# A change to a kernel

A Trainium2 kernel in Tile for eight cores. Each change is traced through the code before it is run; then its result is given, and at the end why.

## The inputs

From the reference program:

~~~python
D_MODEL = 1024
BATCH = 1
SEQ = 256
DEPTH = 2
D_MIX = D_MODEL
D_CONV = D_MIX // 4
D_POOL = D_MIX // 4
D_ATTN = D_MIX // 2
N_HEADS = 4
HEAD_DIM = D_ATTN // (2 * N_HEADS)
V_DIM = 2 * HEAD_DIM
CONV_WIDTH = 31
POOL_WINDOWS = (2, 4, 8, 16)
N_POOL_GROUPS = len(POOL_WINDOWS)
POOL_GROUP_DIM = D_POOL // N_POOL_GROUPS
D_FF = 256 * ((8 * D_MODEL // 3 + 255) // 256)
D_IN = 2 * D_CONV + D_POOL + 3 * D_ATTN
Q_BLOCK = 128
NORM_EPS = 1e-6
kernel_name = "hybrid_conv_pool_diffattn_encoder"
_drawn_inputs = setup_float32
def setup_float32(seed: int = 0) -> dict:
    key = jax.random.key(0)
    ks = iter(jax.random.split(key, 32))
    def nrm(shape, scale):
        return jax.random.normal(next(ks), shape, jnp.float32) * scale
    def gain(shape):
        return 1.0 + 0.02 * jax.random.normal(next(ks), shape, jnp.float32)
    L = DEPTH
    return {
        "x": nrm((BATCH, SEQ, D_MODEL), 1.0),
        "ffn1_norm": gain((L, D_MODEL)),
        "ffn1_w_gate": nrm((L, D_MODEL, D_FF), D_MODEL ** -0.5),
        "ffn1_w_up": nrm((L, D_MODEL, D_FF), D_MODEL ** -0.5),
        "ffn1_w_down": nrm((L, D_FF, D_MODEL), D_FF ** -0.5),
        "mix_norm": gain((L, D_MODEL)),
        "w_in": nrm((L, D_MODEL, D_IN), D_MODEL ** -0.5),
        "conv_dw": nrm((L, CONV_WIDTH, D_CONV), CONV_WIDTH ** -0.5),
        "conv_dw_bias": nrm((L, D_CONV), 0.02),
        "conv_ln_gain": gain((L, D_CONV)),
        "conv_ln_bias": nrm((L, D_CONV), 0.02),
        "pool_w": nrm((L, N_POOL_GROUPS, POOL_GROUP_DIM, POOL_GROUP_DIM), POOL_GROUP_DIM ** -0.5),
        "pool_scale": 1.0 + 0.1 * jax.random.normal(next(ks), (L, D_POOL), jnp.float32),
        "q_norm": gain((L, HEAD_DIM)),
        "k_norm": gain((L, HEAD_DIM)),
        "lambda_q1": nrm((L, HEAD_DIM), 0.1),
        "lambda_k1": nrm((L, HEAD_DIM), 0.1),
        "lambda_q2": nrm((L, HEAD_DIM), 0.1),
        "lambda_k2": nrm((L, HEAD_DIM), 0.1),
        "attn_subln": gain((L, V_DIM)),
        "w_out": nrm((L, D_MIX, D_MODEL), D_MIX ** -0.5),
        "ffn2_norm": gain((L, D_MODEL)),
        "ffn2_w_gate": nrm((L, D_MODEL, D_FF), D_MODEL ** -0.5),
        "ffn2_w_up": nrm((L, D_MODEL, D_FF), D_MODEL ** -0.5),
        "ffn2_w_down": nrm((L, D_FF, D_MODEL), D_FF ** -0.5),
        "post_norm": gain((L, D_MODEL)),
    }
def setup_float32(seed=0):
    import zlib
    import numpy as np
    out = dict(_drawn_inputs(seed))
    spreads = {}
    factors = {'ffn1_norm': 3.661,
     'conv_dw_bias': 3.641,
     'conv_ln_gain': 6.276,
     'conv_ln_bias': 6.417,
     'q_norm': 4.612,
     'k_norm': 4.516,
     'attn_subln': 4.428,
     'ffn2_norm': 5.508}
    for name, (base, spread) in spreads.items():
        noise = np.random.default_rng([zlib.crc32(name.encode()), seed]).standard_normal(out[name].shape)
        drawn = base * np.exp(spread * noise) if base else spread * noise
        out[name] = __import__('jax').numpy.asarray(drawn.astype(out[name].dtype))
    for name, factor in factors.items():
        out[name] = (out[name] * factor).astype(out[name].dtype)
    return out
def setup_inputs():
    return {k: jnp.asarray(v).astype(jnp.bfloat16) for k, v in setup_float32(0).items()}
~~~

## The kernel

This version passes the check below.

~~~python
import math
import numpy as np
import concourse.bass as bass
from concourse import mybir
AF = mybir.ActivationFunctionType
ALU = mybir.AluOpType
AX = mybir.AxisListType
BF = mybir.dt.bfloat16
FH = mybir.dt.float16
F32 = mybir.dt.float32
F32R = mybir.dt.float32r
A8 = ("core_a", "core_b", "hbm")
G8 = [list(range(8))]
EPS = 1e-6
D = 1024
L = 2
CM = (128, 128, 96)
ZC = 143
ZW = 432
SHW = 284
def input_shard_spec():
    return {
        "ffn1_w_gate": (None, None, A8), "ffn1_w_up": (None, None, A8), "ffn1_w_down": (None, None, A8),
        "ffn2_w_gate": (None, None, A8), "ffn2_w_up": (None, None, A8), "ffn2_w_down": (None, None, A8),
        "mix_norm": (None, A8), "ffn2_norm": (None, A8), "post_norm": (None, A8),
        "conv_dw": (None, None, A8), "conv_dw_bias": (None, A8),
        "conv_ln_gain": (None, A8), "conv_ln_bias": (None, A8),
        "pool_w": (None, ("core_a", "core_b"), None, "hbm"), "pool_scale": (None, A8),
        "w_out": (None, None, A8),
    }
def _tables():
    t = np.arange(256)
    c16 = np.zeros((8, 128, 288), np.float16)
    own = np.zeros((8, 128, 4), np.float32)
    for r in range(8):
        h, half = r // 2, r % 2
        w = (2, 4, 8, 16)[h]
        lo, hi = np.clip(t - w // 2, 0, 256), np.clip(t + w // 2, 0, 256)
        cnt = (hi - lo).astype(np.float32)
        m = ((t[:, None] >= lo[None, :]) & (t[:, None] < hi[None, :])).astype(np.float32)
        m = m / cnt[None, :] - np.eye(256, dtype=np.float32)
        c16[r, :, 0:144] = m[0:128, 0:144]
        c16[r, :, 144:288] = m[128:256, 112:256]
        own[r, :, half] = EPS
        own[r, :, 2] = -128.0 * half
        own[r, :, 3] = 2.0 ** (-2.0 * (h + 1))
    return c16.reshape(8 * 128, 288), own.reshape(8 * 128, 4)
def kernel(tc, ins, outs):
    nc = tc.nc
    ET = mybir.EngineType
    with tc.manual_schedule(engines={ET.PE, ET.DVE, ET.Activation, ET.Pool, ET.SP}):
        _body(tc, nc, ins, outs[0])
def _body(tc, nc, ins, out):
    V, S, T, P, SY = nc.vector, nc.scalar, nc.tensor, nc.gpsimd, nc.sync
    c16_d, own_d = [nc.inline_tensor(a, name=n) for a, n in zip(_tables(), ("tabh", "tabo"))]
    with tc.sbuf_pool(name="cst", bufs=1) as cp, tc.sbuf_pool(name="wk", bufs=2) as wk, \
            tc.sbuf_pool(name="big", bufs=1) as big, \
            tc.psum_pool(name="pa", bufs=3) as pa, tc.psum_pool(name="py", bufs=2) as py, \
            tc.psum_pool(name="pm", bufs=3) as pm:
        xin = cp.tile([128, 2, 1024], BF, name="xin")
        xv = ins["x"][0].rearrange("(t p) d -> p t d", p=128)
        ztab = cp.tile([128, ZW + 32], FH, name="ztab")
        g8 = cp.tile([8, 128], BF, name="g8")
        eye4 = cp.tile([128, 128], F32R, name="eye4")
        eyer = cp.tile([128, 128], F32R, name="eyer")
        idt = cp.tile([128, 128], FH, name="idt")
        identb = cp.tile([128, 128], BF, name="identb")
        SY.dma_start(out=xin[:, 0], in_=xv[:, 0])
        S.dma_start(out=g8[:], in_=ins["ffn1_norm"][0].rearrange("(k p) -> k p", p=128))
        SY.dma_start(out=xin[:, 1], in_=xv[:, 1])
        ident = idt[:]
        pe_pid = T.partition_id()
        warm = cp.tile([128, 512], BF, name="warm")
        V.memset(warm[:], 0.0)
        gr = cp.tile([16, 128], BF, name="gr")
        V.memset(gr[:], 0.0)
        V.memset(ztab[:], 0.0)
        P.memset(identb[:], 1.0)
        P.affine_select(out=identb[:], in_=identb[:], compare_op=ALU.is_equal, fill=0.0, base=0, pattern=[[-1, 128]], channel_multiplier=1)
        nhalf = cp.tile([128, 8], F32, name="nhalf")
        P.memset(nhalf[:], -0.5)
        oner = cp.tile([1, 128], BF, name="oner")
        P.memset(oner[:], 1.0)
        onef = cp.tile([1, 128], F32, name="onef")
        P.memset(onef[:], 1.0)
        onec = cp.tile([128, 2, 2], BF, name="onec")
        P.memset(onec[:], 1.0 / D)
        tl = cp.tile([128, 8], F32, name="tl")
        S.activation(tl[:], nhalf[:], AF.Exp)
        for a, n in ((0, "mix_norm"), (2, "ffn2_norm"), (4, "post_norm"), (11, "attn_subln")):
            P.dma_start(out=gr[a:a + 2], in_=ins[n][:, :])
        def load_gains():
            for a, n in ((7, "q_norm"), (9, "k_norm")):
                P.dma_start(out=gr[a:a + 2].rearrange("l (j d) -> l j d", j=2), in_=ins[n][:, :].unsqueeze(1).to_broadcast([2, 2, 64]))
            P.dma_start(out=gr[13:15, 32:64], in_=ins["pool_scale"][:, :])
        W = {}
        for l in range(L):
            for n in (1, 2):
                W[n, l] = (cp.tile([128, 8, 352], BF, name=f"wg{n}{l}"), cp.tile([128, 8, 352], BF, name=f"wu{n}{l}"),
                           cp.tile([128, 8, 2, 128], BF, name=f"wd{n}{l}"), cp.tile([96, 8, 128], BF, name=f"we{n}{l}"))
            W["m", l] = (cp.tile([128, 8, 512], BF, name=f"wi{l}"), cp.tile([64, 8, 128], BF, name=f"wc{l}"),
                         cp.tile([128, 4, 128], BF, name=f"wa{l}"))
        own = cp.tile([128, 4], F32, name="own")
        chh = cp.tile([128, 288], FH, name="chh")
        dlt = cp.tile([128, 256], F32, name="dlt")
        ali = cp.tile([128, 256], FH, name="ali")
        dwr = cp.tile([62, 4, 32], BF, name="dwr")
        vrow = cp.tile([1, 832], BF, name="vrow")
        pw = cp.tile([64, L, 32], BF, name="pw")
        queue = []
        pids = []
        def pid():
            if not pids:
                pids.append(SY.partition_id())
            return pids[0]
        def later(us, out, in_):
            queue.append((us, out, in_, label[0]))
        label = [None]
        def need(*names):
            while any(q[3] in names for q in queue):
                pump(queue[0][0])
        def pump(us, gate=None):
            while queue and us > queue[0][0] / 2:
                t, o, i, _ = queue.pop(0)
                d = SY.dma_start(out=o, in_=i() if callable(i) else i)
                if gate is not None:
                    tc.add_manual_dep(d.ins, gate.ins.name, mybir.DependencyInfo(mybir.DependencyClass.Sync, mybir.DependencyReason.DATA),
                                      reason="load window")
                    gate = None
                us -= t
        def load_gu(n, l):
            wg, wu, _, _ = W[n, l]
            label[0] = ("gu", n, l)
            gv = ins[f"ffn{n}_w_gate"][l].rearrange("(k p) f -> p k f", p=128)
            uv = ins[f"ffn{n}_w_up"][l].rearrange("(k p) f -> p k f", p=128)
            for k in range(0, 8, 2):
                later(0.546, wg[:, k:k + 2], gv[:, k:k + 2])
                later(0.546, wu[:, k:k + 2], uv[:, k:k + 2])
        def load_d(n, l):
            _, _, wd, we = W[n, l]
            label[0] = ("d", n, l)
            dv = ins[f"ffn{n}_w_down"][l].rearrange("(R q) d -> q R d", q=352)
            v2 = dv[0:256].rearrange("(p c) R d -> p R c d", c=2)
            for j in range(0, 8, 2):
                later(0.397, wd[:, j:j + 2], v2[:, j:j + 2])
            for j in (0, 4):
                later(0.546, we[:, j:j + 4], dv[256:352, j:j + 4])
        def load_in(l, part):
            wi = W["m", l][0]
            label[0] = (part, l)
            src = ins["w_in"][l].rearrange("(k p) f -> p k f", p=128)
            cols = {"k": ((128, 128, lambda: 1280 + pid() // 2 * 128),), "q": ((0, 128, lambda: 768 + pid() // 2 * 128),),
                    "c": ((256, 32, lambda: pid() * 32), (288, 32, lambda: 256 + pid() * 32)),
                    "v": ((320, 128, lambda: 1792 + pid() // 2 * 128),), "p": ((448, 64, lambda: 512 + pid() // 2 * 64),)}[part]
            for o, w, c in cols:
                n = 8 if w == 32 else 4
                for j in range(0, 8, n):
                    later({128: 0.728, 64: 0.364, 32: 0.448}[w], wi[:, j:j + n, o:o + w],
                          lambda j=j, n=n, c=c, w=w: src[:, j:j + n, bass.ds(c(), w)])
        def load_out(l):
            _, wc, wa = W["m", l]
            label[0] = ("o", l)
            wo = ins["w_out"][l]
            later(0.728, wa[:], wo[512:1024].rearrange("(h p) d -> p h d", p=128))
            for j in range(2):
                later(0.36, wc[32 * j:32 * j + 32], wo[256 * j:256 * j + 256].rearrange("(R p) d -> p R d", p=32))
        load_gu(1, 0)
        pump(100)
        pid()
        load_d(1, 0)
        pump(100)
        load_in(0, "k")
        pump(0.5)
        held = list(queue)
        queue.clear()
        label[0] = None
        later(0.01, gr[6:7], lambda: ins["ffn1_norm"][1:2, bass.ds(pid() * 128, 128)])
        later(0.01, own[:], lambda: own_d[bass.ds(pid() * 128, 128), :])
        later(0.02, dwr[:], ins["conv_dw"][:, :, :].rearrange("l t c -> (l t) c").unsqueeze(1).to_broadcast([62, 4, 32]))
        for o, n in ((0, "lambda_q1"), (128, "lambda_k1"), (256, "lambda_q2"), (384, "lambda_k2"), (512, "conv_ln_gain"), (576, "conv_ln_bias"),
                     (768, "conv_dw_bias")):
            w = 128 if o < 512 else 64
            later(0.01, vrow[:, o:o + w], ins[n][:, :].flatten().unsqueeze(0))
        later(0.01, vrow[:, 640:768], ins["post_norm"][1:2, :])
        later(0.02, pw[:], ins["pool_w"][:, 0].rearrange("l c d -> c l d"))
        pump(100)
        queue.extend(held)
        load_in(0, "q")
        load_in(0, "c")
        load_in(0, "v")
        label[0] = ("t", 0)
        later(0.21, chh[:], lambda: c16_d[bass.ds(pid() * 128, 128), :])
        load_in(0, "p")
        load_out(0)
        load_gu(2, 0)
        load_d(2, 0)
        load_gu(1, 1)
        load_d(1, 1)
        for p in "kqcvp":
            load_in(1, p)
        load_out(1)
        load_gu(2, 1)
        load_d(2, 1)
        gf = cp.tile([128, 16], F32, name="gf")
        g25 = cp.tile([128, 8], F32, name="g25")
        gq = cp.tile([128, L], F32, name="gq")
        go = cp.tile([128, L], F32, name="go")
        gp1 = cp.tile([128, 1], F32, name="gp1")
        lam = cp.tile([128, L], F32, name="lam")
        lnh = cp.tile([128, 2, L, 32], F32, name="lnh")
        dwf = cp.tile([128, L, 8], F32, name="dwf")
        wt = cp.tile([128, L, 8, 32], FH, name="wt")
        gpf = cp.tile([128, 128], F32, name="gpf")
        def prep_gains():
            gp_ = pa.tile([128, 16], BF, name="gtp", tag="a")
            T.transpose(gp_[:], gr[:], identb[0:16, 0:16])
            V.tensor_copy(gf[:], gp_[:])
            V.tensor_scalar(g25[:, 0:6], gf[:, 0:6], scalar1=0.25, scalar2=None, op0=ALU.mult)
        def prep_rest():
            V.tensor_scalar(dlt[:], dlt[:], scalar1=own[:, 2:3], scalar2=None, op0=ALU.add)
            V.scalar_tensor_tensor(dlt[:], in0=dlt[:], scalar=-1.0, in1=dlt[:], op0=ALU.mult, op1=ALU.max)
            V.tensor_scalar(ali[:], dlt[:], scalar1=own[:, 3:4], scalar2=None, op0=ALU.mult)
            V.tensor_mul(gp1[:], gf[:, 4:5], gf[:, 6:7])
            V.tensor_scalar(g25[:, 6:7], gp1[:], scalar1=0.25, scalar2=None, op0=ALU.mult)
            V.scalar_tensor_tensor(onec[:, 1, 1:2], in0=gf[:, 4:5], scalar=1.0 / D, in1=gf[:, 4:5], op0=ALU.mult, op1=ALU.mult)
            for l in range(L):
                li = 0.8 - 0.6 * math.exp(-0.3 * l)
                V.scalar_tensor_tensor(gq[:, l:l + 1], in0=gf[:, 7 + l:8 + l], scalar=-0.125, in1=gf[:, 9 + l:10 + l], op0=ALU.mult, op1=ALU.mult)
                V.tensor_scalar(go[:, l:l + 1], gf[:, 11 + l:12 + l], scalar1=1.0 - li, scalar2=None, op0=ALU.mult)
        def prep_conv():
            dps = pa.tile([128, L, 31], F32, name="dps", tag="a")
            T.matmul(dps[:].rearrange("p l t -> p (l t)"), dwr[:].rearrange("p g c -> p (g c)"), identb[0:62, 0:62], start=True, stop=True)
            V.memset(dwf[:], 0.0)
            for g in range(4):
                nj = 8 if g < 3 else 7
                V.tensor_copy(dwf[32 * g:32 * g + 32, :, 0:nj], dps[32 * g:32 * g + 32, :, g:31:4])
            for l in range(L):
                P.tensor_tensor(wt[:, l], dwf[:, l].unsqueeze(2).to_broadcast([128, 8, 32]),
                                ztab[:, ZW:ZW + 32].unsqueeze(1).to_broadcast([128, 8, 32]), op=ALU.mult)
        def prep_lam():
            lp = wk.tile([1, 2, L * 64], F32, name="lp", bufs=1)
            V.tensor_tensor(lp[:], vrow[:, 0:512].rearrange("p (i j c) -> p i j c", i=2, j=2)[:, :, 0], vrow[:, 0:512].rearrange("p (i j c) -> p i j c", i=2, j=2)[:, :, 1], op=ALU.mult)
            ld = wk.tile([1, 2, L], F32, name="ld")
            V.tensor_reduce(ld[:], lp[:].rearrange("p i (l d) -> p i l d", l=L), axis=AX.X, op=ALU.add)
            S.activation(ld[:], ld[:], AF.Exp)
            V.tensor_sub(ld[:, 0], ld[:, 1], ld[:, 0])
            for l in range(L):
                li = 0.8 - 0.6 * math.exp(-0.3 * l)
                V.tensor_scalar(ld[:, 0, l:l + 1], ld[:, 0, l:l + 1], scalar1=-li, scalar2=None, op0=ALU.add)
            return ld
        def prep_lam_bcast(ld):
            bc = pa.tile([128, 258], F32, name="bc", tag="a")
            T.matmul(bc[:, 0:256], oner[:], vrow[:, 512:768], start=True, stop=True)
            T.matmul(bc[:, 256:258], onef[:], ld[:, 0], start=True, stop=True)
            return bc
        def rs_pow(src, name="s", dt=F32):
            n = src.shape[-1]
            s = wk.tile([128, n], dt, name=name)
            P.tensor_tensor(s[:], src, nhalf[:, 0:n], op=ALU.pow)
            return s
        def bcast_s(s, p=None):
            bp = pm.tile([128, 256], F32, name="bp", tag="m") if p is None else p.tile([128, 256], F32, name="bp", tag="a")
            for t in range(2):
                T.matmul(bp[:, 128 * t:128 * t + 128], s[:, t:t + 1].to_broadcast([128, 128]), eyer[:], start=True, stop=True)
            sb = wk.tile([128, 256], F32, name="sb")
            S.activation(sb[:], bp[:], AF.Copy)
            return sb
        def keep_warm(n):
            if not n:
                return
            wp = pm.tile([128, 512], F32, name="wp", tag="m")
            for i in range(n):
                T.matmul(wp[:], warm[:, 0:128], warm[:], start=True, stop=True)
        def cast(cc, i, dst, src):
            inc = cc.remote_dma_broadcast_einops(dst, src, remote_sem=cc.sems[i], repeat="R p f -> S p R f")
            cc.wait_inc(cc.sems[i], inc, acquire=[dst])
        def sum_stats(st, nst):
            ms = wk.tile([128, nst, 2], F32, name="ms", tag=f"ms{nst}")
            V.tensor_reduce(ms[:], st[:].rearrange("p r t n -> p n t r"), axis=AX.X, op=ALU.add)
            return ms
        class Ex:
            def __init__(self, tag, nst):
                self.nst = nst
                self.xT = big.tile([128, 8, 256], FH, name=f"xT{tag}", tag=f"xT{tag % 2}")
                self.st = wk.tile([128, 8, 2, nst], F32, name="st", tag=f"st{nst}")
                self.outs = [self.xT[:, :, 0:128], self.xT[:, :, 128:256], self.st[:]]
            def begin(self, xr, gcol):
                self.xr = xr
                self.xgr = wk.tile([128, 256], F32, name="xgr")
                S.activation(self.xgr[:], xr[:], AF.Copy, scale=gcol)
            def run(self, cc, s0, ys, coef, gccol, win, between=0):
                nst, xr = self.nst, self.xr
                xn = wk.tile([128, 256], F32, name="xn", bufs=3)
                sq = wk.tile([128, 256], BF, name="sq")
                sp = pm.tile([128, 2, nst], F32, name="sp", tag="m")
                for t in range(2):
                    sl = slice(128 * t, 128 * t + 128)
                    pay = wk.tile([128, 128], FH, name="pay", bufs=4)
                    def f_pay():
                        return V.scalar_tensor_tensor(pay[:], in0=ys[t][:], scalar=gccol, in1=self.xgr[:, sl], op0=ALU.mult, op1=ALU.add)
                    def f_xn():
                        V.scalar_tensor_tensor(xn[:, sl], in0=ys[t][:], scalar=coef, in1=xr[:, sl], op0=ALU.mult, op1=ALU.add)
                    if t:
                        f_xn()
                        f_pay()
                    else:
                        pump(between, f_pay())
                        f_xn()
                    cast(cc, s0 + t, self.outs[t], pay[:])
                    S.activation(sq[:, sl], xn[:, sl], AF.Square)
                    g_ = T.matmul(sp[:, t], sq[:, sl], onec[:, nst - 1, 0:nst], start=True, stop=True)
                ss = wk.tile([128, 2, nst], F32, name="ss", tag=f"ss{nst}")
                V.tensor_scalar(ss[:, :, 0], sp[:, :, 0], scalar1=EPS / 8, scalar2=None, op0=ALU.add)
                if nst == 2:
                    V.scalar_tensor_tensor(ss[:, :, 1], in0=ss[:, :, 0], scalar=EPS, in1=sp[:, :, 1], op0=ALU.mult, op1=ALU.add)
                pump(win, g_)
                cast(cc, s0 + 2, self.st[:].rearrange("p r t n -> p r (t n)"), ss[:].rearrange("p t n -> p (t n)"))
                return xn
        def lhs(w, k, c):
            return w[:, k, c:256:2] if c < 2 else w[:, k, 256:352]
        def ffn_core(cc, n, l, xT, hall, scale, first=False, mid=None, final=()):
            wg, wu, wd, we = W[n, l]
            need(("gu", n, l))
            early = n == 1 and l == 1
            gate = [pa.tile([128, 256], F32, name="gate", tag="a")[:] for c in range(3)]
            up = [p.tile([128, 256], F32, name="up", tag=a)[:] for p, a in ((py, "y"), (py, "y"), (pm, "m"))]
            def mm(i, c, k, sl=slice(0, 256)):
                T.matmul((gate, up)[i][c][:CM[c], sl], lhs((wg, wu)[i], k, c), xT[:, k, sl], start=(k == 0), stop=(k == 7))
            H0, H1, FU = slice(0, 128), slice(128, 256), slice(0, 256)
            if first:
                for k in range(4):
                    for c in range(2):
                        for i in range(2):
                            mm(i, c, k)
                sb = scale()
                for i, c in ((0, 0), (1, 0), (0, 1)):
                    for k in range(4, 8):
                        mm(i, c, k)
            else:
                for sl in (H0, H1):
                    for i, c in ((0, 0), (1, 0), (0, 1))[:3 if early else 2]:
                        for k in range(8):
                            if (sl, i, k) == (H1, 1, 4):
                                sb = scale()
                            mm(i, c, k, sl)
                if not early:
                    for k in range(8):
                        mm(0, 1, k)
            for i, c in ((0, 2), (1, 1)):
                for k in range(4 if first and c == 1 else 0, 8):
                    mm(i, c, k)
            for sl in (H0, H1):
                for k in range(8):
                    mm(1, 2, k, sl)
            def z_of(c):
                z = wk.tile([128, 256], F32, name="z", bufs=3)
                V.tensor_tensor(z[:CM[c]], gate[c][:CM[c]], sb[:CM[c]], op=ALU.mult)
                th = wk.tile([128, 256], F32, name="th", bufs=3)
                S.activation(th[:CM[c]], z[:CM[c]], AF.Tanh, scale=0.5)
                return z, th
            def gate_of(c, z, th):
                m = CM[c]
                V.scalar_tensor_tensor(th[:m], in0=th[:m], scalar=1.0, in1=z[:m], op0=ALU.add, op1=ALU.mult)
            def times_sb(c, z):
                zs = wk.tile([128, 256], F32, name="zs", bufs=2)
                P.tensor_tensor(zs[:CM[c]], z[:CM[c]], sb[:CM[c]], op=ALU.mult)
                return zs
            def h_of(c, a, b, sls):
                m = CM[c]
                h = wk.tile([128, 256], FH, name="h", bufs=3)
                hop = [V.tensor_tensor(h[:m, sl], a[:m, sl], b[:m, sl], op=ALU.mult) for sl in sls]
                return h, hop
            def send(i, c, h, sl):
                cast(cc, i, hall[:CM[c], c, :, sl], h[:CM[c], sl])
            z0, t0 = z_of(0)
            uu = wk.tile([128, 256], F32, name="uu")
            V.tensor_tensor(uu[:], up[0], sb[:], op=ALU.mult)
            if not early:
                gate_of(0, z0, t0)
            z1, t1 = z_of(1)
            zs1 = times_sb(1, z1)
            if early:
                gate_of(0, z0, t0)
            h0, _ = h_of(0, t0, uu, (H0, H1))
            send(0, 0, h0, H0)
            send(1, 0, h0, H1)
            z2, t2 = z_of(2)
            zs2 = times_sb(2, z2)
            gate_of(1, zs1, t1)
            h1, _ = h_of(1, t1, up[1], (H0, H1))
            send(2, 1, h1, H0)
            gate_of(2, zs2, t2)
            h2, hop = h_of(2, t2, up[2], (H0, H1))
            send(3, 2, h2, H0)
            send(4, 1, h1, H1)
            send(5, 2, h2, H1)
            pump(2.2 if first else 0.4 + 0.4 * l, hop[1])
            if mid:
                mid()
            keep_warm({(1, 0): 3, (2, 0): 0, (1, 1): 0, (2, 1): 0}[n, l])
            need(("d", n, l))
            ys = [py.tile([128, 128], F32, name=f"y{t}", tag="y") for t in range(2)]
            def down(t, c):
                m = CM[c]
                if len(final) and c == 0:
                    T.matmul(ys[t][:], final[t], eye4[:], start=True, stop=False)
                for R in range(8):
                    a, b = (wd[:, R, c] if c < 2 else we[:, R]), hall[:m, c, R, 128 * t:128 * t + 128]
                    if final:
                        a, b = b, a
                    T.matmul(ys[t][:], a, b, start=(c == 0 and R == 0 and not final), stop=(c == 2 and R == 7))
            for t, c in ((0, 0), (1, 0), (0, 1), (0, 2), (1, 1), (1, 2)):
                down(t, c)
            keep_warm(2)
            return ys
        def hall_tile(n, l):
            hall = big.tile([128, 3, 8, 256], FH, name=f"hall{n}{l}", tag=f"hall{n}")
            return hall, [hall[:CM[c], c, :, 128 * t:128 * t + 128] for t in range(2) for c in range(3)]
        def mixer(l, xT, st, tag, xr):
            wi, wc, wa = W["m", l]
            ex = Ex(tag, 1)
            cpy = big.tile([64, 8, 256], FH, name=f"cpy{l}", tag="cpy")
            att = big.tile([128, 8, 128], FH, name=f"att{l}", tag="att")
            bst = wk.tile([128, 8, 12], F32, name="bst")
            with tc.collective(replica_groups=G8, shared_outs=[bst[:], cpy[0:32], cpy[32:64], att[:]] + ex.outs, sems=7) as cc:
                need(("k", l), ("q", l), ("c", l), ("v", l), ("p", l), ("t", l))
                ps = {i: pa.tile([128, 128], F32, name=f"ps{i}", tag="a") for i in ("k0", "q", "k1")}
                cvp = py.tile([128, 2, 64], F32, name="cvp", tag="y")
                mine = pe_pid % 2
                def proj(dst, o, w, t):
                    for k in range(8):
                        T.matmul(dst, xT[:, k, bass.ds(t * 128, 128)], wi[:, k, o:o + w], start=(k == 0), stop=(k == 7))
                vps, pps = [], []
                def proj_v(t):
                    if l:
                        if not t:
                            vp = py.tile([128, 2, 192], F32, name="vpp", tag="y")
                            vps.extend(vp[:, u, 0:128] for u in range(2))
                            pps.extend(vp[:, u, 128:192] for u in range(2))
                            proj_v.both = vp
                        proj(proj_v.both[:, t], 320, 192, t)
                    else:
                        vps.append((py, pm)[t].tile([128, 128], F32, name="vpp", tag="ym"[t])[:])
                        proj(vps[t], 320, 128, t)
                def scale_v(t):
                    S.activation(vpu[:, t, 0:128], vps[t], AF.Copy, scale=s[:, t:t + 1])
                def proj_p():
                    pp = pm.tile([128, 2, 64], F32, name="pp", tag="m")
                    for t in range(2):
                        pps.append(pp[:, t])
                        proj(pps[t], 448, 64, t)
                def scale_p():
                    for t in range(2):
                        S.activation(vpu[:, t, 128:192], pps[t], AF.Copy, scale=s[:, t:t + 1])
                proj(ps["k0"][:], 128, 128, 0)
                proj(ps["q"][:], 0, 128, mine)
                proj(ps["k1"][:], 128, 128, 1)
                for t in range(2):
                    proj(cvp[:, t], 256, 64, t)
                if l:
                    proj_v(0)
                else:
                    keep_warm(2)
                ms = sum_stats(st, 1)
                s = rs_pow(ms[:, 0])
                qk = {i: wk.tile([128, 128], FH, name=f"qk{i}") for i in ps}
                vpu = wk.tile([128, 2, 192], FH, name="vpu")
                zz = wk.tile([128, 2, 32], FH, name="zz")
                sh = wk.tile([128, 2], F32, name="sh")
                m2 = {i: wk.tile([128, 2], F32, name=f"m2{i}") for i in ps}
                r2 = {}
                sqs = {i: wk.tile([128, 2, 65], F32, name=f"sq{i}") for i in ps}
                ms2 = ms[:, 0].unsqueeze(2).to_broadcast([128, 2, 2])
                def square(i):
                    S.activation(sqs[i][:, :, 0:64], ps[i][:].rearrange("p (a d) -> p a d", a=2), AF.Square, scale=0.125)
                def stat(i):
                    V.tensor_reduce(m2[i][:], sqs[i][:], axis=AX.X, op=ALU.add)
                    r2[i] = rs_pow(m2[i][:], name=f"r2{i}")
                def norm_mul(i):
                    V.tensor_tensor(qk[i][:].rearrange("p (a d) -> p a d", a=2), ps[i][:].rearrange("p (a d) -> p a d", a=2),
                                    r2[i][:].unsqueeze(2).to_broadcast([128, 2, 64]), op=ALU.mult)
                def flip_qk(i):
                    tp = pm.tile([128, 128], FH, name=f"tp{i}", tag="m")
                    T.transpose(tp[:], qk[i][:], ident)
                    return tp
                V.tensor_scalar(sqs["k0"][:, :, 64], ms2[:, 0], scalar1=EPS, scalar2=None, op0=ALU.mult)
                square("k0")
                stat("k0")
                V.tensor_scalar(sqs["q"][:, :, 64], ms2[:, 0], scalar1=own[:, 0:1], scalar2=None, op0=ALU.mult)
                V.tensor_scalar(sqs["k1"][:, :, 64], ms2[:, 1], scalar1=EPS, scalar2=None, op0=ALU.mult)
                V.scalar_tensor_tensor(sqs["q"][:, :, 64], in0=ms2[:, 1], scalar=own[:, 1:2], in1=sqs["q"][:, :, 64], op0=ALU.mult, op1=ALU.add)
                square("q")
                square("k1")
                V.tensor_scalar(sh[:], s[:], scalar1=0.5, scalar2=None, op0=ALU.mult)
                stat("q")
                stat("k1")
                tgs = []
                for t in range(2):
                    tg = wk.tile([128, 32], F32, name="tg")
                    S.activation(tg[:], cvp[:, t, 32:64], AF.Tanh, scale=sh[:, t:t + 1])
                    tgs.append(tg)
                norm_mul("k0")
                norm_mul("q")
                kT = wk.tile([128, 256], FH, name="kT")
                qT = wk.tile([128, 128], FH, name="qT")
                tp = flip_qk("k0")
                S.activation(kT[:, 0:128], tp[:], AF.Copy)
                if l:
                    proj_v(1)
                    scale_v(0)
                tp = flip_qk("q")
                if not l:
                    proj_v(0)
                    scale_v(0)
                for t in range(2):
                    V.scalar_tensor_tensor(tgs[t][:], in0=tgs[t][:], scalar=1.0, in1=cvp[:, t, 0:32], op0=ALU.add, op1=ALU.mult)
                for t in range(2):
                    V.tensor_scalar(zz[:, t], tgs[t][:], scalar1=sh[:, t:t + 1], scalar2=None, op0=ALU.mult)
                norm_mul("k1")
                V.tensor_scalar(qT[:], tp[:], scalar1=gq[:, l:l + 1], scalar2=None, op0=ALU.mult)
                tp = flip_qk("k1")
                S.activation(kT[:, 128:256], tp[:], AF.Copy)
                if l:
                    scale_v(1)
                zs_p = pa.tile([128, SHW], F32, name="zsp", tag="a")
                for g in range(4):
                    for t in range(2):
                        m0 = ZC - 128 * t - 15 + g
                        T.matmul(zs_p[32 * g:32 * g + 32, :], zz[:, t], ztab[:, m0:m0 + SHW], start=(t == 0), stop=(t == 1))
                zsh = wk.tile([128, SHW], FH, name="zsh")
                S.activation(zsh[:], zs_p[:], AF.Copy)
                sc = [pa.tile([128, 256], F32, name="sc", tag="a") for c in range(2)]
                for c in range(2):
                    T.matmul(sc[c][:], qT[64 * c:64 * c + 64, :], kT[64 * c:64 * c + 64, :], start=True, stop=True)
                mn = wk.tile([128, 2], F32, name="mn")
                Z = wk.tile([128, 2], F32, name="Z")
                pT = [wk.tile([128, 2, 128], FH, name=f"pT{c}") for c in range(2)]
                pes = []
                for c in range(2):
                    sb_ = wk.tile([128, 256], F32, name="scb")
                    V.tensor_tensor_reduce(sb_[:], in0=sc[c][:], in1=ali[:], scale=1.0, scalar=3.0e38, op0=ALU.add, op1=ALU.min, accum_out=mn[:, c:c + 1])
                    pe = wk.tile([128, 256], FH, name="pe")
                    S.activation(pe[:], sb_[:], AF.Exp, bias=mn[:, c:c + 1], scale=-1.0, accum_out=Z[:, c:c + 1])
                    pes.append(pe)
                if l:
                    keep_warm(1)
                else:
                    proj_v(1)
                    scale_v(1)
                ct = pa.tile([128, 2, 32], F32, name="ct", tag="a")
                for t in range(2):
                    for j in range(8):
                        T.matmul(ct[:, t], zsh[:, 128 * t + 4 * j:128 * t + 4 * j + 128], wt[:, l, j], start=(j == 0), stop=False)
                    T.matmul(ct[:, t], oner[:], vrow[:, 768 + 32 * l:800 + 32 * l], start=False, stop=True)
                b6 = wk.tile([128, 2, 6], F32, name="b6")
                g_ = V.bn_stats(b6[:, 0], ct[:, 0])
                V.bn_stats(b6[:, 1], ct[:, 1])
                pump(2.0 if l else 3.3, g_)
                cast(cc, 0, bst[:], b6[:].rearrange("p t s -> p (t s)"))
                for c in range(2):
                    pt_p = pm.tile([128, 2, 128], FH, name="ptp", tag="m")
                    for j in range(2):
                        T.transpose(pt_p[:, j], pes[c][:, 128 * j:128 * j + 128], ident)
                    V.tensor_copy(pT[c][:], pt_p[:])
                if l:
                    keep_warm(2)
                else:
                    proj_p()
                scale_p()
                O = [py.tile([128, 128], F32, name="O", tag="y") for c in range(2)]
                def attend(c):
                    for j in range(2):
                        T.matmul(O[c][:], pT[c][:, j], vpu[:, j, 0:128], start=(j == 0), stop=(j == 1))
                attend(0)
                attend(1)
                dp = pm.tile([64, 256], F32, name="dp", tag="m")
                for o, j, t, a, z in ((0, 0, 0, True, True), (112, 112, 0, True, False), (112, 144, 1, False, True), (144, 176, 1, True, True)):
                    n = 32 if o == 112 else 112
                    T.matmul(dp[:, o:o + n], vpu[:, t, 128:192], chh[:, j:j + n], start=a, stop=z)
                dT = wk.tile([64, 256], FH, name="dT")
                S.activation(dT[:], dp[:], AF.Copy)
                ex.begin(xr, gf[:, 2 + l:3 + l])
                rz = wk.tile([128, 2], F32, name="rz")
                V.reciprocal(rz[:], Z[:])
                mv = wk.tile([128, 2, 2], F32, name="mv")
                bv = bst[:].rearrange("p r (t s) -> p r t s", t=2)
                for t in range(2):
                    V.bn_aggr(mv[:, t], bv[:, :, t])
                V.tensor_scalar(mv[:, :, 1], mv[:, :, 1], scalar1=EPS, scalar2=None, op0=ALU.add)
                rc = rs_pow(mv[:, :, 1], name="rc")
                o1 = wk.tile([128, 128], F32, name="o1")
                V.tensor_scalar(o1[:], O[0][:], scalar1=rz[:, 0:1], scalar2=None, op0=ALU.mult)
                V.tensor_mul(rz[:, 1:2], rz[:, 1:2], lam[:, l:l + 1])
                cpl = wk.tile([64, 256], FH, name="cpl")
                keep_warm(2)
                yp = pm.tile([64, 256], F32, name="yp", tag="m")
                T.matmul(yp[32:64, :], pw[:, l], dT[:], start=True, stop=True)
                S.activation(cpl[32:64, :], yp[32:64, :], AF.Copy, scale=gf[32:64, 13 + l:14 + l])
                keep_warm(4)
                V.scalar_tensor_tensor(o1[:], in0=O[1][:], scalar=rz[:, 1:2], in1=o1[:], op0=ALU.mult, op1=ALU.add)
                osq = wk.tile([128, 128], F32, name="osq")
                om = wk.tile([128, 1], F32, name="om")
                V.tensor_tensor_reduce(osq[:], in0=o1[:], in1=o1[:], scale=1.0 / 128, scalar=EPS, op0=ALU.mult, op1=ALU.add, accum_out=om[:])
                ro = rs_pow(om[:], name="ro")
                cast(cc, 1, cpy[32:64], cpl[32:64, :])
                cn = wk.tile([128, 2, 32], F32, name="cn")
                for t in range(2):
                    V.tensor_scalar(cn[:, t], ct[:, t], scalar1=mv[:, t, 0:1], scalar2=rc[:, t:t + 1], op0=ALU.subtract, op1=ALU.mult)
                V.tensor_tensor(cn[:], cn[:], lnh[:, 0, l].unsqueeze(1).to_broadcast([128, 2, 32]), op=ALU.mult)
                on = wk.tile([128, 128], FH, name="on")
                V.tensor_scalar(on[:], o1[:], scalar1=ro[:], scalar2=None, op0=ALU.mult)
                oT_p = pm.tile([128, 128], FH, name="oTp", tag="m")
                T.transpose(oT_p[:], on[:], ident)
                V.tensor_tensor(cn[:], cn[:], lnh[:, 1, l].unsqueeze(1).to_broadcast([128, 2, 32]), op=ALU.add)
                cth = wk.tile([128, 2, 32], F32, name="cth")
                S.activation(cth[:], cn[:], AF.Tanh)
                oT = wk.tile([128, 128], FH, name="oT")
                V.tensor_scalar(oT[:], oT_p[:], scalar1=go[:, l:l + 1], scalar2=None, op0=ALU.mult)
                cast(cc, 2, att[:], oT[:])
                cy = wk.tile([128, 2, 32], FH, name="cy")
                V.scalar_tensor_tensor(cy[:], in0=cth[:], scalar=1.0, in1=cn[:], op0=ALU.add, op1=ALU.mult)
                keep_warm(2)
                cT_p = pm.tile([32, 256], FH, name="cTp", tag="m")
                for t in range(2):
                    T.transpose(cT_p[:, 128 * t:128 * t + 128], cy[:, t], ident)
                pump(1.7, S.activation(cpl[0:32, :], cT_p[:], AF.Copy))
                cast(cc, 3, cpy[0:32], cpl[0:32, :])
                need(("o", l))
                keep_warm(3)
                ys = [py.tile([128, 128], F32, name=f"yw{t}", tag="y") for t in range(2)]
                for t in range(2):
                    for h in range(4):
                        T.matmul(ys[t][:], wa[:, h], att[:, 2 * h + t, :], start=(h == 0), stop=False)
                for t in range(2):
                    for R in range(8):
                        T.matmul(ys[t][:], wc[:, R], cpy[:, R, 128 * t:128 * t + 128], start=False, stop=(R == 7))
                keep_warm(2)
                xn = ex.run(cc, 4, ys, 1.0, gf[:, 2 + l:3 + l], 100 if l else 4.8)
            return ex, xn
        P.tensor_copy(eyer[:], identb[:])
        P.tensor_scalar(eye4[:], identb[:], scalar1=4.0, scalar2=None, op0=ALU.mult)
        P.tensor_copy(idt[:], identb[:])
        P.tensor_copy(ztab[:, ZC:ZC + 128], identb[:])
        for g in range(4):
            gs = slice(32 * g, 32 * g + 32)
            P.tensor_copy(ztab[gs, ZW:ZW + 32], identb[gs, gs])
        load_gains()
        P.iota(dlt[:], [[1, 256]], base=0, channel_multiplier=-1, allow_small_or_imprecise_dtypes=True)
        wp = pm.tile([128, 512], F32, name="wp", tag="m")
        for i in range(3):
            T.matmul(wp[:], warm[:, 0:128], warm[:], start=True, stop=True)
        g10p = pm.tile([128, 8], BF, name="g10p", tag="m")
        T.transpose(g10p[:], g8[:], identb[0:8, 0:8])
        g10 = cp.tile([128, 8], F32, name="g10")
        V.tensor_copy(g10[:], g10p[:])
        ms0 = wk.tile([128, 2], F32, name="ms0")
        def sum0(t):
            junk = wk.tile([128, 1024], BF, name="junk", bufs=1)
            S.activation(junk[:], xin[:, t], AF.Square, accum_out=ms0[:, t:t + 1])
        sum0(0)
        xT = big.tile([128, 8, 256], FH, name="xTs", tag="xT0")
        xps = []
        def flip(k, t):
            T.transpose(xps[k][:, 128 * t:128 * t + 128], xin[:, t, 128 * k:128 * k + 128], identb[:])
        for k in range(6):
            xps.append((pa, py, pm)[k % 3].tile([128, 256], BF, name="xp", tag="aym"[k % 3]))
            flip(k, 0)
        for k in range(8):
            if k > 5:
                xps.append((pa, py)[k - 6].tile([128, 256], BF, name="xp", tag="ay"[k - 6]))
                flip(k, 0)
            flip(k, 1)
            if k in (2, 5):
                S.activation(xT[:, k], xps[k][:], AF.Copy, scale=g10[:, k:k + 1])
            else:
                V.tensor_scalar(xT[:, k], xps[k][:], scalar1=g10[:, k:k + 1], scalar2=None, op0=ALU.mult)
            if k == 5:
                sum0(1)
        v0 = wk.tile([128, 2], F32, name="v0")
        V.tensor_scalar(v0[:], ms0[:], scalar1=1.0 / D, scalar2=EPS, op0=ALU.mult, op1=ALU.add)
        s0 = rs_pow(v0[:], name="s0", dt=F32R)
        xr = wk.tile([128, 256], F32, name="xr0")
        ld = []
        def start_residual():
            prep_gains()
            xop = pa.tile([128, 256], BF, name="xop", tag="a")
            for t in range(2):
                T.transpose(xop[:, 128 * t:128 * t + 128], xin[:, t, bass.ds(pe_pid * 128, 128)], identb[:])
            V.tensor_copy(xr[:], xop[:])
            prep_conv()
            prep_rest()
            ld.append(prep_lam())
        def rstd_of(st):
            return lambda: bcast_s(rs_pow(sum_stats(st, 1)[:, 0], name="sr", dt=F32R))
        tag = 1
        scale = lambda: bcast_s(s0)
        for l in range(L):
            hall, ho = hall_tile(1, l)
            ex = Ex(tag, 1)
            tag += 1
            with tc.collective(replica_groups=G8, shared_outs=ho + ex.outs, sems=9) as cc:
                ys = ffn_core(cc, 1, l, xT, hall, scale, first=(l == 0), mid=post_residual if l else start_residual)
                ex.begin(xr, gf[:, l:l + 1])
                xr = ex.run(cc, 6, ys, 0.25, g25[:, l:l + 1], 4.7 if l else 6.7, between=0.7 * l)
            if l == 0:
                bc = prep_lam_bcast(ld[0])
                V.tensor_copy(lam[:], bc[:, 256:258])
                V.tensor_scalar(lnh[:].rearrange("p a l c -> p (a l c)"), bc[:, 0:128], scalar1=0.5, scalar2=None, op0=ALU.mult)
                V.tensor_scalar(gpf[:], bc[:, 128:256], scalar1=0.25, scalar2=None, op0=ALU.mult)
            ex, xr = mixer(l, ex.xT, ex.st, tag, xr)
            tag += 1
            xT = ex.xT
            scale = rstd_of(ex.st)
            if l == 0:
                hall, ho = hall_tile(2, l)
                ex = Ex(tag, 2)
                tag += 1
                with tc.collective(replica_groups=G8, shared_outs=ho + ex.outs, sems=9) as cc:
                    ex.begin(xr, gp1[:])
                    ys = ffn_core(cc, 2, l, xT, hall, scale)
                    xr1 = ex.run(cc, 6, ys, 0.25, g25[:, 6:7], 4.7, between=0.7)
                xT = ex.xT
                st2 = ex.st
                xr = wk.tile([128, 256], F32, name="xrp")
                post = []
                def scale(st2=st2, post=post):
                    ms = sum_stats(st2, 2)
                    sb = bcast_s(rs_pow(ms[:, 1], name="s12", dt=F32R))
                    post.append(rs_pow(ms[:, 0], name="s1", dt=F32R))
                    return sb
                def post_residual(post=post, xr1=xr1, xr=xr):
                    sb1 = bcast_s(post[0], pa)
                    V.scalar_tensor_tensor(xr[:], in0=xr1[:], scalar=gf[:, 4:5], in1=sb1[:], op0=ALU.mult, op1=ALU.mult)
        xrr = wk.tile([128, 256], F32R, name="xrr", bufs=1)
        S.activation(xrr[:], xr[:], AF.Copy)
        hall, ho = hall_tile(2, 1)
        xf = big.tile([128, 2, 8, 128], FH, name="xf")
        stf = wk.tile([128, 9, 2], F32, name="stf")
        V.memset(stf[:, 8], EPS)
        ssf = wk.tile([128, 2], F32, name="ssf")
        with tc.collective(replica_groups=G8, shared_outs=ho + [xf[:, 0], xf[:, 1], stf[:, 0:8, 0:1], stf[:, 0:8, 1:2]], sems=10) as cc:
            ys = ffn_core(cc, 2, 1, xT, hall, scale, final=[xrr[:, 128 * t:128 * t + 128] for t in range(2)])
            xns = []
            for t in range(2):
                pf = wk.tile([128, 128], FH, name="pf")
                V.tensor_tensor(pf[:], ys[t][:], gpf[:], op=ALU.mult)
                cast(cc, 6 + t, xf[:, t], pf[:])
                sj = wk.tile([128, 128], F32, name="sj")
                S.activation(sj[:], ys[t][:], AF.Square, scale=1.0 / 128, accum_out=ssf[:, t:t + 1])
                cast(cc, 8 + t, stf[:, 0:8, t:t + 1], ssf[:, t:t + 1])
        ob = wk.tile([128, 2, 1024], BF, name="ob", bufs=1)
        sf = []
        def final_rstd(t):
            msf = wk.tile([128, 1], F32, name="msf")
            V.tensor_reduce(msf[:], stf[:, :, t], axis=AX.X, op=ALU.add)
            sf.append(rs_pow(msf[:]))
        def final_scale(t, j):
            o, i = ob[:, t, 512 * j:512 * j + 512], xf[:, t, 4 * j:4 * j + 4].rearrange("p r d -> p (r d)")
            if j > t:
                S.activation(o, i, AF.Copy, scale=sf[t][:, 0:1])
            else:
                V.tensor_scalar(o, i, scalar1=sf[t][:, 0:1], scalar2=None, op0=ALU.mult)
            (SY, S)[j].dma_start(out=out[0, 128 * t:128 * t + 128, 512 * j:512 * j + 512], in_=o)
        final_rstd(0)
        final_scale(0, 0)
        final_rstd(1)
        final_scale(0, 1)
        for j in range(2):
            final_scale(1, j)
~~~

## The check

Each version is built for the chip and then run in the instruction-level simulator with its race detector on. The run must end, and the outputs must be finite and agree with the reference within bounds. A version can fail by a data race, a semaphore race, a deadlock, NaN or inf, wrong values, a read of memory that it has not written, or a refusal by the build. The simulator fills memory that was never written with NaN and refuses most reads of bytes that still belong to an earlier tile. Tile gives a tile its slot at its first write; tiles of one tag take their slots in the order in which the code first writes them, while other ready work may be reordered; a deadlock over slots is found when the kernel is built. The race detector takes semaphore waits and drains, with what follows from them, as order. Queue order serves between TensorE's matmuls and transposes, except in the row-tile case below; on another engine it does not order a compute instruction's write after an earlier compute instruction's read, whatever the distance. It also counts as data races, when nothing orders them, two engines on one PSUM bank and 32-partition quadrant, reads included; two matmuls from different row tiles of one tiling mode into one bank and quadrant; and two Pool instructions in which different Q7 cores both read or both write the same 16 partitions, the cores being counted from each operand's start partition. A wait on an engine's compute instruction covers its earlier compute instructions. Most reads of SBUF or PSUM bytes last written under another tensor's name are refused, padding included.

## Change 1, to the kernel above

~~~diff
--- before.py
+++ after.py
@@ -217,9 +217,6 @@
             V.tensor_copy(gf[:], gp_[:])
             V.tensor_scalar(g25[:, 0:6], gf[:, 0:6], scalar1=0.25, scalar2=None, op0=ALU.mult)
         def prep_rest():
-            V.tensor_scalar(dlt[:], dlt[:], scalar1=own[:, 2:3], scalar2=None, op0=ALU.add)
-            V.scalar_tensor_tensor(dlt[:], in0=dlt[:], scalar=-1.0, in1=dlt[:], op0=ALU.mult, op1=ALU.max)
-            V.tensor_scalar(ali[:], dlt[:], scalar1=own[:, 3:4], scalar2=None, op0=ALU.mult)
             V.tensor_mul(gp1[:], gf[:, 4:5], gf[:, 6:7])
             V.tensor_scalar(g25[:, 6:7], gp1[:], scalar1=0.25, scalar2=None, op0=ALU.mult)
             V.scalar_tensor_tensor(onec[:, 1, 1:2], in0=gf[:, 4:5], scalar=1.0 / D, in1=gf[:, 4:5], op0=ALU.mult, op1=ALU.mult)
@@ -494,6 +491,9 @@
                 V.tensor_scalar(sh[:], s[:], scalar1=0.5, scalar2=None, op0=ALU.mult)
                 stat("q")
                 stat("k1")
+                if not l:
+                    P.tensor_scalar(dlt[:], dlt[:], scalar1=own[:, 2:3], scalar2=0.0, op0=ALU.add, op1=ALU.abs_max)
+                    P.tensor_scalar(ali[:], dlt[:], scalar1=own[:, 3:4], scalar2=None, op0=ALU.mult)
                 tgs = []
                 for t in range(2):
                     tg = wk.tile([128, 32], F32, name="tg")
~~~

### Trace

1. Diff, in order. Hunk one removes three DVE instructions from `prep_rest`: add `own[:, 2:3]` to `dlt`, take max(-d, d), and scale by `own[:, 3:4]` into `ali`. Hunk two adds two Pool instructions to `mixer`, after `stat("k1")` and under `if not l`. They are an in-place `tensor_scalar` on `dlt` with add then abs_max, and a `tensor_scalar` into `ali`. The buffers are `dlt` [128,256] F32, `ali` [128,256] FH and `own` [128,4] F32, all in pool `cst` with bufs=1. No PSUM bank, tag, semaphore count or shape changes.

2. Are the values the same? `P.iota(dlt[:], [[1, 256]], base=0, channel_multiplier=-1, ...)` gives j - p. `own[r, :, 2] = -128.0 * half` makes it j - p - 128·half.
 - Rank 0, p=0: j=0 gives 0 and j=255 gives 255.
 - Rank 1, p=127: j=0 gives -255, and abs_max with 0.0 gives 255.
 - Middle, rank 1, p=0, j=100: -28 becomes 28.

 The removed max(-d, d) gives the same numbers. Multiplying by 2^(-2(h+1)) peaks at 63.75 for h=0, within fp16. Integers up to 255 times a power of two take at most eight significant bits, and the smallest nonzero value, 2^-8, is a normal fp16, so the values are exact and identical.

3. Who writes each input before its first read, and under which name? `dlt` is written by the iota, which stands before the layer loop. `own` is written by `later(0.01, own[:], ...)`, drained by the `pump(100)` that follows it, long before `mixer`. Tile records both as producers and makes the Pool instruction wait on them. No unwritten bytes are met.

4. Does another reader of `ali` or `dlt` come before the new write? `ali` appears only in `V.tensor_tensor_reduce(sb_[:], in0=sc[c][:], in1=ali[:], ...)`, after the new lines in program order, at l=0 and l=1. At l=0 DVE reads it across engines, so a wait on the Pool instruction is generated. At l=1 no rewrite happens, and the constant-pool slot still holds the l=0 data. `dlt` has no reader left in `prep_rest`.

5. Does Pool-to-Pool order hold? The Trainium skill's GPSIMD page warns that consecutive Pool instructions are no barrier between Q7 cores. The chain is iota writes `dlt`, abs_max reads and writes `dlt`, scale reads `dlt`. Every operand starts at partition 0 and spans 128, so core k touches 16k..16k+15 each time. Tile also tracks the RAW and WAW on `dlt`. The in-place operand has identical input and output patterns, so no element is overwritten ahead of its own read. The two-different-cores rule finds no pair here.

6. Neighbours on Pool: before are the `rs_pow` calls for "q" and "k1", each with its own output tile; the next compute instruction after is `rc`, through `rs_pow(mv[:, :, 1], name="rc")`. Disjoint bytes. `own` is only read, also by DVE in `own[:, 0:1]` and `own[:, 1:2]`; the table is never rewritten.

7. Which waits left with the removed block? DVE formerly met the `own` DMA and the iota in `prep_rest`. The first later DVE use of `own` is `V.tensor_scalar(sqs["q"][:, :, 64], ..., scalar1=own[:, 0:1], ...)`. Tile derives waits from the accesses that exist, so that instruction carries the DMA wait itself. The remaining `prep_rest` lines read `gf` or `gp1`, written by DVE, and are tracked likewise.

8. Can the queue stall in a circle? The new Pool instructions wait only on the `own` DMA and earlier Pool work; neither needs anything from later in `mixer`. DVE's later wait on `ali` points backward in program order. `ali` takes its slot here, at its first write, and no other tile in `cst` has its tag. Pool is delayed by two 256-element instructions, which costs time only.

9. Is each operand legal? Everything is SBUF, so Pool's PSUM ban is not touched. `scalar1` is a [128,1] fp32 pointer, `scalar2` an immediate. Pool `tensor_scalar` is already in the code with an immediate mult (`eye4`), and `ALU.pow` runs through `tensor_tensor`. The Trainium skill does not say whether `abs_max` or a pointer scalar is accepted by Pool's `tensor_scalar`. This stays the one open risk, a build refusal, with no printed line showing a fault.

10. Weighing: the values agree exactly, all producers precede, and all orders are tracked accesses. The riskiest new access is DVE's `in1=ali[:]` across engines, closed by Tile's RAW wait on the Pool write of `ali`. The forecast is a pass, with a residual chance of refusal over the Pool operation.

Verdict before the run: it passes the check (chance of passing: 85 in 100).

### Result

The version was refused by the build.

~~~text
AssertionError: tensor_scalar on nc.gpsimd: op0=add and op1=abs_max must each be one of bypass, add, subtract, mult, max, min, is_equal, is_gt, is_ge, is_le, is_lt, the Pool engine's TENSOR_SCALAR op set (neuron-cc: NCC_IXCG966 "Instruction engine check failed (Pool)"; a bit-vector op pair is a Vector-engine-only form there, NCC_IBIR766). not_equal and the bit-vector ops run on nc.vector.tensor_scalar; divide, pow, mod and abs_max on neither engine's tensor_scalar
~~~

## Trying a fix

The build refuses `tensor_scalar on nc.gpsimd` for the pair `op0=add and op1=abs_max`. The added line `P.tensor_scalar(dlt[:], dlt[:], ..., op0=ALU.add, op1=ALU.abs_max)` sets it off: add is in the printed Pool set, abs_max is not, and the message excludes abs_max from the Vector form too. Step 9 left this question open. The other Pool `tensor_scalar` lines use mult only. A repair on Pool can form |d| from listed operations. Comparing d with 0 and subtracting 0.5 gives 0.5 or -0.5; multiplying by d gives |d|/2, and the last scale restores the factor 2. The kernel already runs a Pool `tensor_tensor` mult on F32 and FH inputs, for `wt`. `ali` can hold the signs, so no new tile is needed.

~~~diff
--- before.py
+++ after.py
@@ -493,6 +493,8 @@
                 stat("k1")
                 if not l:
-                    P.tensor_scalar(dlt[:], dlt[:], scalar1=own[:, 2:3], scalar2=0.0, op0=ALU.add, op1=ALU.abs_max)
-                    P.tensor_scalar(ali[:], dlt[:], scalar1=own[:, 3:4], scalar2=None, op0=ALU.mult)
+                    P.tensor_scalar(dlt[:], dlt[:], scalar1=own[:, 2:3], scalar2=None, op0=ALU.add)
+                    P.tensor_scalar(ali[:], dlt[:], scalar1=0.0, scalar2=0.5, op0=ALU.is_ge, op1=ALU.subtract)
+                    P.tensor_tensor(dlt[:], dlt[:], ali[:], op=ALU.mult)
+                    P.tensor_scalar(ali[:], dlt[:], scalar1=own[:, 3:4], scalar2=2.0, op0=ALU.mult, op1=ALU.mult)
                 tgs = []
                 for t in range(2):
~~~

All operations of the three `tensor_scalar` calls are on the printed list. For d=-255 at h=0 the chain gives -0.5, 127.5 and 63.75, and d=0 gives 0, all exact. Every operand starts at partition 0, and the rewrite of `ali` follows its read through the dependence on `dlt`. No space is added. The remaining risk is a further build rule on a Pool pointer scalar or on the mixed comparison pair, which the first refusal may have hidden. Chance of passing: 88 in 100.

The patched version passed the check.

The run confirms that the build accepts the four Pool instructions, pointer scalars included, and that the outputs agree; the patched version was not run on a chip. The patch cures the fault: the refused operation is gone and the table is unchanged. The whole computation stays on Pool, which gives up only the two-instruction form. The removed mult-and-max line on Vector would also mend it, but would take back that part of the move.

## Why change 1 failed

Each operation of a `tensor_scalar` has to be in the set of the engine that runs it; the rule comes from the build's assertion. Before the change the absolute value was formed on DVE by `scalar_tensor_tensor` with scalar -1.0, mult and max, so these lines never met that limit.

On a chip. The build refuses this version, so no program exists and nothing reaches a chip.

The trace in hindsight. Step 9 met the right place and stopped short: it left the refusal as a residual chance. The evidence it set beside that, `eye4`'s immediate `mult` and `ALU.pow` through `tensor_tensor`, concerns another op and another instruction, so neither supports `abs_max` in Pool's `tensor_scalar`. Its other doubt, the pointer scalar, was unfounded: the patched version passes with two of them on Pool.

The printed kernel had a hint: the removed code built the absolute value from -1, `mult` and `max`, and `ALU.abs_max` occurs nowhere in it. That does not prove a ban, but it left the new op without any support.

Step 10 then forecast a pass, which is false: it kept the unproved op as a residual chance, though nothing in the kernel supported it. The values in step 2 recount correctly: 255, -255, -28 and 63.75.

To carry over. When a change gives an instruction an ALU op that it does not use elsewhere in the kernel, check each op against that engine's set for that very instruction; support for another op, or for the op in `tensor_tensor`, does not carry over to `tensor_scalar`.
